# A change to a kernel

A Trainium2 kernel in Tile for eight cores. Each change is traced through the code before it is run; then its result is given, and at the end why.

## The inputs

From the reference program:

~~~python
D_MODEL = 1024
BATCH = 1
SEQ = 1024
DEPTH = 1
CTX_LEN = 256
GRID_W = 64
HEAD_DIM = 128
N_HEADS_GDN = 4
N_HEADS_RET = 4
W_GDN = N_HEADS_GDN * HEAD_DIM
W_RET = N_HEADS_RET * HEAD_DIM
MIX_WIDTH = W_GDN + W_RET
IN_COLS = 4 * W_GDN + 4 * N_HEADS_GDN + 4 * W_RET
CONV_K = 5
CHUNK = 64
D_FF = ((8 * D_MODEL + 3 * 256 - 1) // (3 * 256)) * 256
ROPE_THETA = 10000.0
ROPE_SEQ_PAIRS = 16
ROPE_ROW_PAIRS = 24
ROPE_COL_PAIRS = 24
HALF = HEAD_DIM // 2
NORM_EPS = 1e-6
kernel_name = "hybrid_gdn_retention_dit_block"
_drawn_inputs = setup_float32
def setup_float32(seed: int = 0) -> dict:
    key = jax.random.key(0)
    ks = jax.random.split(key, 19)
    f32 = jnp.float32
    def nrm(k, shape, scale):
        return scale * jax.random.normal(k, shape, f32)
    x = nrm(ks[0], (BATCH, SEQ, D_MODEL), 1.0)
    c = nrm(ks[1], (BATCH, D_MODEL), 1.0)
    ctx = nrm(ks[2], (BATCH, CTX_LEN, D_MODEL), 1.0)
    c_ctx = nrm(ks[3], (D_MODEL,), 1.0)
    ada_w = nrm(ks[4], (DEPTH, D_MODEL, 6 * D_MODEL), D_MODEL ** -0.5)
    ada_b = nrm(ks[5], (DEPTH, 6 * D_MODEL), 0.02)
    norm_mix_g = 1.0 + nrm(ks[6], (DEPTH, D_MODEL), 0.05)
    norm_ffn_g = 1.0 + nrm(ks[7], (DEPTH, D_MODEL), 0.05)
    w_in = nrm(ks[8], (DEPTH, D_MODEL, IN_COLS), D_MODEL ** -0.5)
    conv_w = nrm(ks[9], (DEPTH, CONV_K, 3 * W_GDN), CONV_K ** -0.5)
    gdn_a_log = jnp.log(jax.random.uniform(ks[10], (DEPTH, 2, N_HEADS_GDN), f32, 1.0, 16.0))
    dt = jnp.exp(jax.random.uniform(ks[11], (DEPTH, 2, N_HEADS_GDN), f32, math.log(1e-3), math.log(1e-1)))
    gdn_dt_bias = dt + jnp.log(-jnp.expm1(-dt))
    gdn_norm_g = 1.0 + nrm(ks[12], (DEPTH, HEAD_DIM), 0.05)
    heads = jnp.arange(N_HEADS_RET, dtype=f32)
    ret_decay_logit = jnp.log(2.0 ** (5.0 + heads) - 1.0) + nrm(ks[13], (DEPTH, 2, N_HEADS_RET), 0.01)
    ret_norm_g = 1.0 + nrm(ks[14], (DEPTH, HEAD_DIM), 0.05)
    w_out = nrm(ks[15], (DEPTH, MIX_WIDTH, D_MODEL), MIX_WIDTH ** -0.5)
    w_ffn_in = nrm(ks[16], (DEPTH, D_MODEL, 2 * D_FF), D_MODEL ** -0.5)
    w_ffn_out = nrm(ks[17], (DEPTH, D_FF, D_MODEL), D_FF ** -0.5)
    final_g = 1.0 + nrm(ks[18], (D_MODEL,), 0.05)
    return {"x": x, "c": c, "ctx": ctx, "c_ctx": c_ctx, "ada_w": ada_w, "ada_b": ada_b,
            "norm_mix_g": norm_mix_g, "norm_ffn_g": norm_ffn_g, "w_in": w_in, "conv_w": conv_w,
            "gdn_a_log": gdn_a_log, "gdn_dt_bias": gdn_dt_bias, "gdn_norm_g": gdn_norm_g,
            "ret_decay_logit": ret_decay_logit, "ret_norm_g": ret_norm_g, "w_out": w_out,
            "w_ffn_in": w_ffn_in, "w_ffn_out": w_ffn_out, "final_g": final_g}
def setup_float32(seed=0):
    import zlib
    import numpy as np
    out = dict(_drawn_inputs(seed))
    spreads = {}
    factors = {'gdn_norm_g': 3.69, 'ret_norm_g': 3.294}
    for name, (base, spread) in spreads.items():
        noise = np.random.default_rng([zlib.crc32(name.encode()), seed]).standard_normal(out[name].shape)
        drawn = base * np.exp(spread * noise) if base else spread * noise
        out[name] = jnp.asarray(drawn.astype(out[name].dtype))
    for name, factor in factors.items():
        out[name] = (out[name] * factor).astype(out[name].dtype)
    return out
def setup_inputs():
    return {k: jnp.asarray(v).astype(jnp.bfloat16) for k, v in setup_float32(0).items()}
~~~

## The kernel

This version passes the check below. Parts that the changes do not touch are left out, as marked.

~~~python
import contextlib
import ml_dtypes
import numpy as np
from concourse import bass, mybir
from concourse.replica_groups import PhysicalAddress, get_dma_mask_from_physical, logical_to_physical_core_id
BF = mybir.dt.bfloat16
F32 = mybir.dt.float32
U16 = mybir.dt.uint16
AF = mybir.ActivationFunctionType
ALU = mybir.AluOpType
AX = mybir.AxisListType
PSUM = bass.MemoryType.PSUM
ds = bass.ds
GROUPS = [list(range(8))]
LNEXP = "natural_log_exp_and_others"
EPS = 1e-6
# ... lines 17 to 29 left out
CONST_NAMES = ["ident", "L1f", "L2f", "L1b", "L2b", "NEGf", "NEGb", "nm16", "bm16", "mlo", "mup",
# ... lines 31 to 51 left out
    cols = [np.asarray(t[n], dtype=np.float32) for n in CONST_NAMES]
    tail = np.zeros((128, 32), np.float32)
# ... lines 54 to 68 left out
def kernel(tc, ins, outs):
    nc = tc.nc
    V, S, G, T = nc.vector, nc.scalar, nc.gpsimd, nc.tensor
    pid = nc.partition_id()
    hd = pid & 3
# ... lines 74 to 77 left out
    with tc.manual_schedule(engines={ACTE}), tc.tile_pool(name="glob", bufs=1) as gp:
        S.preload_act_table_set(LNEXP)
        w_in = ins["w_in"][0].rearrange("(k p) c -> p k c", p=128)
# ... lines 81 to 85 left out
        NCST = len(CONST_NAMES) * 128
# ... lines 87 to 90 left out
        C = {n: cst[:, i * 128:(i + 1) * 128] for i, n in enumerate(CONST_NAMES)}
        tail = cst[:, NCST:]
        ident = idt[:]
        C["ident"] = ident
        hp = gp.tile([128, 6], BF, name="hp")
        yT = gp.tile([128, 1024], BF, name="yT")
        yall = gp.tile([128, 8, 128], BF, name="yall")
        md = gp.tile([128, 48], F32, name="md")
        gb12 = gp.tile([128, 2, 1024], BF, name="gb12")
        fgb = gp.tile([128, 1024], BF, name="fgb")
        cols = gp.tile([128, 96], F32, name="cols")
        wo = gp.tile([128, 8, 1024], BF, name="wo")
        wfi = gp.tile([128, 8, 2, 2304], BF, name="wfi")
        xpp = tc.tile_pool(name="xp", bufs=1)
        xp = xpp.__enter__()
        sh = {
            "kT": xp.tile([128, 1280], BF, name="kT"),
            "vtok": xp.tile([128, 10, 128], BF, name="vtok"),
            "qT": xp.tile([128, 1024], BF, name="qT"),
            "abx": xp.tile([128, 10, 4], F32, name="abx"),
# ... lines 111 to 120 stand in the diff
        mixp = tc.tile_pool(name="mix", bufs=1)
# ... lines 122 to 127 stand in the diff
        dg = mp.tile([128, 15, 128], BF, name="dg")
        def after(dma, trig):
            tc.add_manual_dep(dma.ins, trig.ins.name, mybir.DependencyInfo(mybir.DependencyClass.Sync, mybir.DependencyReason.DATA), reason="dma turn")
            return dma
        with tc.tile_pool(name="pre", bufs=1) as pp, tc.tile_pool(name="prep", bufs=1, space=PSUM) as pps:
# ... lines 133 to 154 left out
            with tc.collective(replica_groups=GROUPS, shared_outs=[e1[:], wfi[:]], sems=3) as cc:
                def allgather(i, dst, src):
                    inc = cc.remote_dma_broadcast_einops(dst, src, remote_sem=cc.sems[i], repeat="R p f -> S p R f")
                    cc.wait_inc(cc.sems[i], inc, acquire=[dst])
# ... lines 159 to 189 left out
                for i in range(2):
# ... lines 191 to 196 left out
                    S.activation(mv[:, :, 0:32], xcp[:, 4 * i:4 * i + 4, :], AF.Copy)
                    tg = allgather(1 + i, every[i], mine[i][:])
                after(wslice(0), tg)
# ... lines 200 to 205 stand in the diff
                    V.tensor_scalar(dg[:, i, :], ident, cols[:, 66 + i:67 + i], None, ALU.mult)
                sm = pp.tile([128, 32], F32, name="sm")
                V.tensor_reduce(sm[:], e1[:].rearrange("p r f -> p f r"), AX.X, ALU.add)
# ... lines 209 to 212 left out
                for k in range(8):
                    ev = every[k // 4].rearrange("p r (k t) -> p k r t", k=4)[:, k % 4, :, :]
                    V.tensor_scalar(hT[:, k, 256:1280].rearrange("p (r t) -> p r t", r=8), ev[:, :, 32:160],
# ... lines 216 to 222 stand in the diff
                    src = logical_to_physical_core_id(arm.logical)
                    dst = logical_to_physical_core_id(arm.logical - me + (me ^ 4))
                    if (me < 4) == up:
                        pa = PhysicalAddress.from_phys(dst)
                        for i, t in items:
                            cc.remote_dma(t, t, remote_sem=cc.sems[i], pid=pa.pnc, routing_id=pa.rid,
                                          dma_engine_mask=get_dma_mask_from_physical(src, dst))
                    else:
                        cc.wait_entry_barrier(synchronizes=[t for _, t in items])
# ... lines 232 to 250 stand in the diff
                after(nc.sync.dma_start(out=wo[:, k, :], in_=ins["w_out"][0, k * 128:(k + 1) * 128, :]), tm2)
            for k in range(8):
                for u in range(2):
# ... lines 254 to 286 stand in the diff
            tgy = cc.last_trigger
        with tc.tile_pool(name="post", bufs=1, reuse_waits="tile") as pp, tc.tile_pool(name="postp", bufs=1, space=PSUM, reuse_waits="tile") as pps:
# ... lines 289 to 324 left out
            with tc.collective(replica_groups=GROUPS, shared_outs=[fall[:]], sems=1) as cc:
# ... lines 326 to 356 left out
                for arm in tc.SwitchCoreId([mybir.EngineType.Pool], n=128):
# ... lines 358 to 360 left out
                    if me:
                        pa = PhysicalAddress.from_phys(dst)
                        cc.remote_dma(fall[:, me, :], fin[:], remote_sem=cc.sems[0], pid=pa.pnc, routing_id=pa.rid,
                                      dma_engine_mask=get_dma_mask_from_physical(src, dst))
                    else:
                        cc.wait_entry_barrier(synchronizes=[fall[:]])
                        cc.wait_inc(cc.sems[0], sum(bin(get_dma_mask_from_physical(logical_to_physical_core_id(arm.logical + r), dst)).count("1") for r in range(1, 8)), acquire=[fall[:]])
            with tc.If(pid < 1):
                nc.sync.dma_start(out=out_r[:, 1:8, :], in_=fall[:, 1:8, :])
@contextlib.contextmanager
def mid_pools(tc, nmm):
# ... lines 372 to 381 stand in the diff
            for i in range(nb):
                for k in range(8):
                    T.matmul(pj[:, i, :], hT[:, k, (b0 + i) * 128:(b0 + i + 1) * 128], wsl[:, k, 256:400], start=(k == 0), stop=(k == 7))
# ... lines 385 to 390 stand in the diff
    ab = sh["abx"]
    hpf = p.tile([128, 2], F32, name="hpf")
    V.tensor_copy(hpf[:, 0:1], hp[:, d:d + 1])
    V.tensor_copy(hpf[:, 1:2], hp[:, 2 + d:3 + d])
    na = p.tile([128, 1], F32, name="na")
    S.activation(na[:], hpf[:, 0:1], AF.Exp)
    z = p.tile([128, 2, 10], F32, name="z")
    e = p.tile([128, 2, 10], F32, name="e")
    V.tensor_scalar(z[:, 0, :], ab[:, :, d], hpf[:, 1:2], None, ALU.add)
    V.tensor_scalar(z[:, 1, :], ab[:, :, 2 + d], -1.0, None, ALU.mult)
    V.scalar_tensor_tensor(e[:], z[:], -1.0, z[:], ALU.mult, ALU.min)
# ... lines 402 to 408 stand in the diff
    ident = C["ident"]
    with tc.manual_schedule(engines={mybir.EngineType.PE}), tc.tile_pool(name="gd", bufs=1, reuse_waits="tile") as p, \
            tc.tile_pool(name="gps", bufs=7, space=PSUM, reuse_waits="tile") as ps:
        def mm(shape=None, dt=F32):
            return ps.tile(shape or [128, 512], dt, name="mm", tag="mm")
        U = [p.tile([128, 1286], BF, name=f"U{j}") for j in range(3)]
# ... lines 415 to 418 left out
        spans = [(0, 256, 2), (256, 512, 260), (768, 512, 772)]
        def proj(j):
            for (t0, n, u0) in spans:
                if j == 0 and t0 == 0:
                    continue
                pj = mm()
                for k in range(8):
                    T.matmul(pj[:, :n], wsl[:, k, j * 128:(j + 1) * 128], hT[:, k, t0:t0 + n], start=(k == 0), stop=(k == 7))
                if t0 == 768:
                    V.tensor_copy(U[j][:, u0:u0 + n], pj[:, :n])
                else:
                    S.activation(U[j][:, u0:u0 + n], pj[:, :n], AF.Copy)
        def conv(j, dst, o):
            for (t0, n, u0) in spans:
                if j == 0 and t0 == 0:
                    continue
                pj = mm()
                for i in range(5):
                    T.matmul(pj[:, :n], dg[:, 5 * j + i, :], U[j][:, u0 + i - 2:u0 + i - 2 + n], start=(i == 0), stop=(i == 4))
# ... lines 438 to 444 stand in the diff
            for c0 in range(0, n, 128):
                for i in range(5):
# ... lines 447 to 460 stand in the diff
    ident = C["ident"]
    kT, qT, vtok = sh["kT"], sh["qT"], sh["vtok"]
    order = list(range(10)) if d == 0 else [1, 0] + list(range(9, 1, -1))
    groups = [order[0:4], order[4:8], order[8:10]]
# ... lines 465 to 500 stand in the diff
        l0 = 2 if gi == 0 else 0
        nl = nb - l0
        kkp = mm([128, nb, 128])
# ... lines 504 to 509 left out
        E = p.tile([128, nb, 128], BF, name=f"E{gi}")
# ... lines 511 to 522 left out
        for it in range(15):
            xp = mm([128, nb, 16])
            for i in range(nb):
                rhs = tail[:, 0:16] if it == 0 else xc[:, i, :]
                T.matmul(xp[:, i, :], a16[:, i, :], rhs, start=True, stop=True)
            xc = w.tile([128, nb, 16], BF, name="xc", tag=f"xc{gi}", bufs=2)
# ... lines 529 to 536 stand in the diff
        V.tensor_tensor(X[:].rearrange("p i (s c) -> p i s c", c=16), xc[:].unsqueeze(2).broadcast_to([128, nb, 8, 16]),
                        C["bm16"].rearrange("p (s c) -> p s c", c=16).unsqueeze(1).broadcast_to([128, nb, 8, 16]), ALU.mult)
        XT = p.tile([128, nb, 128], BF, name=f"XT{gi}")
        xtp = mm([128, nb, 128], BF)
# ... lines 541 to 546 stand in the diff
            lo = [(s + lv, s) for s in range(0, 128, 2 * lv)]
            up = [(s, s + lv) for s in range(0, 128, 2 * lv)]
            xpos, xtpos = (lo, up) if d == 0 else (up, lo)
# ... lines 550 to 569 left out
            else:
                if lv < 64:
                    for (r, c) in xpos:
                        V.tensor_copy(X[r:r + lv, :, c:c + lv], yp[r:r + lv, :, c:c + lv])
# ... lines 574 to 635 stand in the diff
    live = [True] * 3
    sg = scan()
    t = steps = 0
    while any(live):
        for gi in range(3):
            if live[gi] and t >= SKEW * gi:
                try:
                    next(gens[gi])
# ... lines 644 to 650 stand in the diff
        yield
    for _ in sg:
        yield
def gate_rows(tc, C, md, e2, cols, gb12, p, ps):
    nc = tc.nc
    V, S, G, T = nc.vector, nc.scalar, nc.gpsimd, nc.tensor
    ident = C["ident"]
    V.tensor_reduce(md[:, 16:48], e2[:].rearrange("p r f -> p f r"), AX.X, ALU.add)
    V.tensor_tensor(md[:, 16:48], md[:, 16:48], cols[:, 16:48], ALU.add)
    V.tensor_scalar(md[:, 32:40], md[:, 32:40], 1.0, None, ALU.add)
    V.tensor_tensor(md[:, 32:40], md[:, 32:40], cols[:, 56:64], ALU.mult)
    mdb = p.tile([128, 48], BF, name="mdb")
# ... lines 663 to 683 stand in the diff
    oT, ob, qT, sz = sh["oT"], sh["ob"], sh["qT"], sh["sz"]
    with tc.tile_pool(name="gn", bufs=1, reuse_waits="tile") as p, tc.tile_pool(name="gnp", bufs=1, space=PSUM, reuse_waits="tile") as ps:
# ... lines 686 to 698 stand in the diff
            V.tensor_tensor(oT[:, sl], oT[:, sl], ob[:, sl], ALU.add)
            S.activation(osq[:, sl], oT[:, sl], AF.Square)
            T.matmul(fps[h][:], C["ones"], qsq[:, sl], start=True, stop=False)
# ... lines 702 to 722 stand in the diff
                pj = mm()
                for k in range(8):
                    T.matmul(pj[:, :n], wsl[:, k, j * 128:(j + 1) * 128], hT[:, k, t0:t0 + n], start=(k == 0), stop=(k == 7))
                u = w.tile([128, 512], BF, name="ru", tag="ru")
                S.activation(u[:, :n], pj[:, :n], AF.Copy)
                rp = mm()
                T.matmul(rp[:, :n], C["rot"], u[:, :n], start=True, stop=True)
                a = w.tile([128, 512], BF, name="ra", tag="ra")
                bq = w.tile([128, 512], BF, name="rb", tag="rb")
# ... lines 732 to 856 stand in the diff
~~~

## The check

Each version is built for the chip and then run in the instruction-level simulator with its race detector on. The run must end, and the outputs must be finite and agree with the reference within bounds. A version can fail by a data race, a semaphore race, a deadlock, NaN or inf, wrong values, a read of memory that it has not written, or a refusal by the build. The simulator fills memory that was never written with NaN and refuses most reads of bytes that still belong to an earlier tile. Tile gives a tile its slot at its first write; tiles of one tag take their slots in the order in which the code first writes them, while other ready work may be reordered; a deadlock over slots is found when the kernel is built.

## Change 1, to the kernel above

~~~diff
--- before.py
+++ after.py
@@ -111,10 +111,17 @@
             "sz": xp.tile([128, 1024], BF, name="sz"),
             "ob": xp.tile([128, 1024], BF, name="ob"),
             "oT": xp.tile([128, 1024], F32, name="oT"),
-            "rq": xp.tile([128, 1280], BF, name="rq"),
-            "rk": xp.tile([128, 1280], BF, name="rk"),
             "rv": xp.tile([128, 10, 128], BF, name="rv"),
             "g2": xp.tile([128, 2, 10], F32, name="g2"),
+            "sk": xp.tile([128, 2, 10], F32, name="sk"),
+            "gb": xp.tile([128, 10], BF, name="gb"),
+            "gcs": xp.tile([128, 3, 10], F32, name="gcs"),
+            "gc": xp.tile([128, 3, 10], F32, name="gc"),
+            "lg": xp.tile([128, 2], F32, name="lg"),
+            "gch": xp.tile([128, 2], F32, name="gch"),
+            "zt": xp.tile([128, 2], F32, name="zt"),
+            "Ms": xp.tile([128, 128], BF, name="Ms"),
+            "xi": xp.tile([128, 2, 128], BF, name="xi"),
         }
         e2 = xp.tile([128, 8, 32], F32, name="e2")
         m2 = xp.tile([128, 32], F32, name="m2")
@@ -122,6 +129,7 @@
         mp = mixp.__enter__()
         hT = mp.tile([128, 8, 1280], BF, name="hT")
         wsl = mp.tile([128, 8, 528], BF, name="wsl")
+        wz = mp.tile([128, 8, 128], BF, name="wz")
         rt = mp.tile([128, 2560], BF, name="rt")
         adaw2 = mp.tile([128, 4096], BF, name="adaw2")
         csil = mp.tile([128, 2], BF, name="csil")
@@ -200,6 +208,7 @@
                 after(nc.sync.dma_start(out=cst[:], in_=consts_d[:]), tg)
                 after(nc.sync.dma_start(out=rt[:], in_=rope_d[:]), tg)
                 after(wslice(3), tg)
+                after(nc.sync.dma_start(out=wz[:], in_=w_in[:, :, ds(hd * 128 + 1536, 128)]), tg)
                 after(nc.sync.dma_start(out=adaw2[:], in_=ins["ada_w"][0, :, 2048:6144]), tg)
                 V.tensor_copy(cols[:, 0:81], pvp[:, 0:81])
                 for i in (*range(5, 15), *range(5)):
@@ -216,7 +225,7 @@
                                     smv[:, 8 + k, 0:1], smv[:, k, 0:1], ALU.mult, ALU.add)
                     S.activation(hT[:, k, 0:256].rearrange("p (r t) -> p r t", r=8), ev[:, :, 0:32], AF.Identity,
                                  scale=smv[:, 8 + k, 1:2], bias=smv[:, k, 1:2])
-        with tc.collective(replica_groups=GROUPS, shared_outs=[yall[:], sh["kT"][:], sh["vtok"][:], sh["qT"][:], sh["abx"][:], sh["ob"][:], e2[:]], sems=7) as cc:
+        with tc.collective(replica_groups=GROUPS, shared_outs=[yall[:], sh["kT"][:], sh["vtok"][:], sh["qT"][:], sh["abx"][:], sh["ob"][:], sh["sz"][:], sh["sk"][:], e2[:]], sems=9) as cc:
             def pair_send(items, up):
                 for arm in tc.SwitchCoreId([mybir.EngineType.Pool], n=128):
                     me = arm.logical % 8
@@ -232,19 +241,19 @@
                         for i, t in items:
                             cc.wait_inc(cc.sems[i], bin(get_dma_mask_from_physical(dst, src)).count("1"), acquire=[t])
             with tc.If(pid >= 4):
-                ret_gate_proj(tc, hT, wsl, hd, sh)
+                ret_gate_proj(tc, C, tail, hp, hT, wsl, hd, sh)
             pair_send([(0, sh["abx"][:])], False)
             with tc.If(pid < 4) as arm:
                 gdn_proj(tc, C, hT, wsl, dg, hp, sh)
             with arm.Else():
-                ret_proj(tc, C, hT, wsl, rt, hp, sh)
+                ret_proj(tc, C, cols, hT, wsl, wz, rt, hp, sh, wfl, yT)
             with tc.tile_pool(name="adp2", bufs=1, space=PSUM, reuse_waits="tile") as pps:
                 ad2 = pps.tile([128, 32], F32, name="ad2")
                 for n in range(32):
                     T.matmul(ad2[:, n:n + 1], adaw2[:, n * 128:(n + 1) * 128], csil[:, 0:1], start=True, stop=True)
                 tm2 = V.tensor_copy(m2[:], ad2[:])
             mixp.__exit__(None, None, None)
-            pair_send([(1, sh["kT"][:]), (2, sh["vtok"][:]), (3, sh["qT"][:])], True)
+            pair_send([(7, sh["sk"][:]), (1, sh["kT"][:]), (2, sh["vtok"][:]), (3, sh["qT"][:])], True)
             inc = cc.remote_dma_broadcast_einops(e2[:], m2[:], remote_sem=cc.sems[6], repeat="R p f -> S p R f")
             cc.wait_inc(cc.sems[6], inc, acquire=[e2[:]])
             for k in range(8):
@@ -254,33 +263,20 @@
                     after(nc.sync.dma_start(out=wfi[:, k, u, :], in_=ins["w_ffn_in"][0, k * 128:(k + 1) * 128, u * 2816:u * 2816 + 2304]), tm2)
             after(nc.sync.dma_start(out=fgb[:], in_=ins["final_g"][:].unsqueeze(0).to_broadcast([128, 1024])), tm2)
             with tc.If(pid < 4) as arm:
-                with mid_pools(tc, 4) as (p, w, ps, sc):
+                with mid_pools(tc, 5) as (p, w, ps, sc):
                     for _ in gdn_mid(tc, C, tail, hp, sh, 0, p, w, ps, sc):
                         pass
-                    for _ in gate_rows(tc, C, md, e2, cols, gb12, p, ps):
+                    gate_rows(tc, C, md, e2, cols, gb12, p, ps)
+            with arm.Else():
+                with mid_pools(tc, 5) as (p, w, ps, sc):
+                    for _ in gdn_mid(tc, C, tail, hp, sh, 1, p, w, ps, sc):
                         pass
-            with arm.Else():
-                with mid_pools(tc, 3) as (p, w, ps, sc):
-                    rm = ret_mid(tc, C, tail, hp, sh, p, w, ps, sc)
-                    for _ in range(4):
-                        next(rm)
-                    gr = gate_rows(tc, C, md, e2, cols, gb12, p, ps)
-                    ny = 0
-                    for _ in gdn_mid(tc, C, tail, hp, sh, 1, p, w, ps, sc):
-                        if 10 <= ny:
-                            next(gr, None)
-                        if ny >= 18:
-                            next(rm, None)
-                        ny += 1
-                    for _ in rm:
-                        pass
-                    for _ in gr:
-                        pass
-            pair_send([(4, sh["ob"][:])], False)
+            pair_send([(8, sh["sz"][:]), (4, sh["ob"][:])], False)
             with tc.If(pid < 4) as arm:
                 gdn_norm(tc, C, cols, sh, yT)
             with arm.Else():
-                ret_norm(tc, C, cols, sh, yT)
+                with mid_pools(tc, 5) as (p, w, ps, sc):
+                    gate_rows(tc, C, md, e2, cols, gb12, p, ps)
             xpp.__exit__(None, None, None)
             inc = cc.remote_dma_broadcast_einops(yall[:], yT[:].rearrange("p (s f) -> p s f", s=8), remote_sem=cc.sems[5], rearrange="R p S f -> S p R f")
             cc.wait_inc(cc.sems[5], inc, acquire=[yall[:]])
@@ -372,10 +368,10 @@
     with tc.tile_pool(name="md", bufs=1, reuse_waits="tile") as p, tc.tile_pool(name="mw", bufs=2, reuse_waits="tile") as w, \
             tc.tile_pool(name="mps", bufs=nmm, space=PSUM, reuse_waits="tile") as ps, tc.tile_pool(name="msc", bufs=1, space=PSUM, reuse_waits="tile") as sc:
         yield p, w, ps, sc
-def ret_gate_proj(tc, hT, wsl, hd, sh):
+def ret_gate_proj(tc, C, tail, hp, hT, wsl, hd, sh):
     nc = tc.nc
     V, S, T = nc.vector, nc.scalar, nc.tensor
-    with tc.tile_pool(name="gp0", bufs=1, space=PSUM, reuse_waits="tile") as ps:
+    with tc.tile_pool(name="gp0", bufs=1, space=PSUM, reuse_waits="tile") as ps, tc.tile_pool(name="gt0", bufs=1, reuse_waits="tile") as p:
         for b0 in range(0, 10, 3):
             nb = min(3, 10 - b0)
             pj = ps.tile([128, nb, 144], F32, name=f"abp{b0}")
@@ -385,6 +381,29 @@
             V.tensor_copy(sh["abx"][:, b0:b0 + nb, :].unsqueeze(3),
                           pj[:, :, 128:144].rearrange("p b (i h) -> p b i h", h=4)[:, :, :, ds(hd, 1)])
             S.activation(sh["rv"][:, b0:b0 + nb, :], pj[:, :, 0:128], AF.Copy)
+        lg, gch, zt, Ms, xi = sh["lg"], sh["gch"], sh["zt"], sh["Ms"], sh["xi"]
+        l2 = p.tile([128, 2], F32, name="l2")
+        V.tensor_copy(lg[:], hp[:, 4:6])
+        V.scalar_tensor_tensor(l2[:], lg[:], -1.0, lg[:], ALU.mult, ALU.min)
+        S.activation(l2[:], l2[:], AF.Exp)
+        S.activation(l2[:], l2[:], AF.Ln, bias=1.0)
+        V.scalar_tensor_tensor(lg[:], lg[:], 0.0, l2[:], ALU.min, ALU.subtract)
+        nlg = p.tile([128, 2], F32, name="nlg")
+        V.tensor_scalar(nlg[:], lg[:], -1.0, None, ALU.mult)
+        dcl = p.tile([128, 2, 128], F32, name="dcl")
+        V.tensor_scalar(dcl[:, 0, :], C["dmat"], 0.0, None, ALU.max)
+        V.tensor_scalar(dcl[:, 1, :], C["dmat"], 0.0, None, ALU.min)
+        S.activation(gch[:], lg[:], AF.Exp, scale=128.0)
+        for d in range(2):
+            S.activation(zt[:, d:d + 1], tail[:, 16 + d:17 + d], AF.Exp, scale=lg[:, d:d + 1])
+        M = p.tile([128, 2, 128], F32, name="M")
+        S.activation(M[:, 0, :], dcl[:, 0, :], AF.Exp, scale=lg[:, 0:1])
+        S.activation(M[:, 1, :], dcl[:, 1, :], AF.Exp, scale=nlg[:, 1:2])
+        V.tensor_tensor(M[:, 0, :], M[:, 0, :], C["mle"], ALU.mult)
+        V.tensor_tensor(M[:, 1, :], M[:, 1, :], C["mge"], ALU.mult)
+        V.tensor_tensor(Ms[:], M[:, 0, :], M[:, 1, :], ALU.add)
+        S.activation(xi[:, 0, :], C["rowf"], AF.Exp, scale=lg[:, 0:1])
+        S.activation(xi[:, 1, :], C["rowb"], AF.Exp, scale=lg[:, 1:2])
 def gate_scalars(tc, hp, sh, d, p):
     nc = tc.nc
     V, S = nc.vector, nc.scalar
@@ -402,7 +421,14 @@
     S.activation(e[:], e[:], AF.Exp)
     S.activation(e[:], e[:], AF.Ln, bias=1.0)
     V.scalar_tensor_tensor(sh["g2"][:], z[:], 0.0, e[:], ALU.max, ALU.add)
-    V.tensor_scalar(sh["g2"][:, 0, :], sh["g2"][:, 0, :], na[:, 0:1], -1.0, ALU.mult, ALU.mult)
+    V.tensor_scalar(sh["gb"][:], sh["g2"][:, 0, :], na[:, 0:1], -1.0, ALU.mult, ALU.mult)
+def gate_sums(tc, C, sh, d, gcp):
+    nc = tc.nc
+    V, S, T = nc.vector, nc.scalar, nc.tensor
+    L1, L2 = (C["L1f"], C["L2f"]) if d == 0 else (C["L1b"], C["L2b"])
+    for q, l in enumerate((L2, L1, C["ones"])):
+        T.matmul(gcp[:, q, :], l, sh["gb"][:], start=True, stop=True)
+    V.tensor_copy(sh["gcs"][:], gcp[:])
 def gdn_proj(tc, C, hT, wsl, dg, hp, sh):
     nc = tc.nc
     V, S, G, T = nc.vector, nc.scalar, nc.gpsimd, nc.tensor
@@ -438,7 +464,11 @@
                 S.activation(dst[:, t0 - o:t0 - o + n], pj[:, :n], AF.Silu)
         proj(1)
         proj(2)
+        gate_scalars(tc, hp, sh, 0, p)
         conv(1, sh["kT"], 0)
+        ksq = p.tile([128, 1280], BF, name="ksq")
+        for (t0, n, u0) in spans:
+            V.tensor_tensor(ksq[:, t0:t0 + n], sh["kT"][:, t0:t0 + n], sh["kT"][:, t0:t0 + n], ALU.mult)
         proj(0)
         for (t0, n, u0) in spans:
             pj = mm()
@@ -447,14 +477,16 @@
                     a = u0 + c0 + i - 2
                     T.matmul(pj[:, c0:c0 + 128], U[2][:, a:a + 128], dg[:, 10 + i, :], start=(i == 0), stop=(i == 4))
             S.activation(sh["vtok"][:, t0 // 128:(t0 + n) // 128, :], pj[:, :n], AF.Silu)
+        gate_sums(tc, C, sh, 0, mm([128, 3, 10]))
+        skp = mm([128, 10])
+        for b in range(10):
+            T.matmul(skp[:, b:b + 1], ksq[:, b * 128:(b + 1) * 128], C["ones"][:, 0:1], start=True, stop=True)
+        ssk = p.tile([128, 10], F32, name="ssk")
+        V.tensor_scalar(ssk[:], skp[:], EPS, None, ALU.add)
         conv(0, sh["qT"], 256)
         S.preload_act_table_set(LNEXP)
-        gate_scalars(tc, hp, sh, 0, p)
-        for (t0, n, u0) in spans[1:]:
-            pj = mm()
-            for k in range(8):
-                T.matmul(pj[:, :n], wsl[:, k, 400:528], hT[:, k, t0:t0 + n], start=(k == 0), stop=(k == 7))
-            V.tensor_copy(sh["sz"][:, t0 - 256:t0 - 256 + n], pj[:, :n])
+        S.activation(sh["sk"][:, 0, :], ssk[:], AF.Ln)
+        S.activation(sh["sk"][:, 1, :], sh["sk"][:, 0, :], AF.Exp, scale=0.5)
 def gdn_mid(tc, C, tail, hp, sh, d, p, w, ps, sc):
     nc = tc.nc
     V, S, G, T = nc.vector, nc.scalar, nc.gpsimd, nc.tensor
@@ -465,36 +497,20 @@
     L1, L2, NEG = (C["L1f"], C["L2f"], C["NEGf"]) if d == 0 else (C["L1b"], C["L2b"], C["NEGb"])
     def mm(shape=None, dt=F32):
         return ps.tile(shape or [128, 512], dt, name="mm", tag="mm")
-    gb = p.tile([128, 10], BF, name="gb")
-    V.tensor_copy(gb[:], sh["g2"][:, 0, :])
-    gcp = mm([128, 3, 10])
-    for q, l in enumerate((L2, L1, C["ones"])):
-        T.matmul(gcp[:, q, :], l, gb[:], start=True, stop=True)
-    S.preload_act_table_set(LNEXP)
-    ksq = p.tile([128, 1280], BF, name="ksq", tag="ksq")
-    V.tensor_tensor(ksq[:], kT[:], kT[:], ALU.mult)
-    skp = mm([128, 10])
-    for b in range(10):
-        T.matmul(skp[:, b:b + 1], ksq[:, b * 128:(b + 1) * 128], C["ones"][:, 0:1], start=True, stop=True)
-    ssk = p.tile([128, 10], F32, name="ssk")
-    V.tensor_scalar(ssk[:], skp[:], EPS, None, ALU.add)
-    nk = p.tile([128, 10], F32, name="nk")
-    S.activation(ssk[:], ssk[:], AF.Ln)
-    S.activation(nk[:], ssk[:], AF.Exp, scale=0.5)
+    gb, sk = sh["gb"], sh["sk"]
+    gc, gcs = sh["gc"], sh["gcs"]
     lb = p.tile([128, 3, 10], F32, name="lb")
-    gc = p.tile([128, 3, 10], F32, name="gc")
-    V.scalar_tensor_tensor(lb[:, 1, :], sh["g2"][:, 1, :], -1.0, ssk[:], ALU.mult, ALU.subtract)
-    V.tensor_tensor(lb[:, 0, :], lb[:, 1, :], gcp[:, 0, :], ALU.subtract)
-    V.tensor_tensor(lb[:, 2, :], lb[:, 1, :], gcp[:, 1, :], ALU.add)
-    S.activation(gc[:, 0, :], gcp[:, 0, :], AF.Exp)
-    S.activation(gc[:, 2, :], gcp[:, 2, :], AF.Exp)
+    nk = sk[:, 1, :]
+    V.scalar_tensor_tensor(lb[:, 1, :], sh["g2"][:, 1, :], -1.0, sk[:, 0, :], ALU.mult, ALU.subtract)
+    V.tensor_tensor(lb[:, 0, :], lb[:, 1, :], gcs[:, 0, :], ALU.subtract)
+    V.tensor_tensor(lb[:, 2, :], lb[:, 1, :], gcs[:, 1, :], ALU.add)
+    S.activation(gc[:, 0, :], gcs[:, 0, :], AF.Exp)
+    S.activation(gc[:, 2, :], gcs[:, 2, :], AF.Exp)
     S.activation(gc[:, 1, :], lb[:, 2, :], AF.Exp)
-    yield
-    vt = p.tile([128, 10, 128], BF, name="vt")
+    kv = p.tile([128, 10, 2, 128], BF, name="kv")
     ktok = p.tile([128, 10, 128], BF, name="ktok")
-    kg = p.tile([128, 10, 128], BF, name="kg")
     kd = p.tile([128, 10, 128], BF, name="kd")
-    W, E, NT, A16, XX, XTT, WT, PT, QD, XC, T1 = ({} for _ in range(11))
+    U, AT, PT, QM = {}, {}, {}, {}
     def prep(gi):
         bl = groups[gi]
         nb = len(bl)
@@ -529,8 +545,8 @@
             V.tensor_tensor(xc[:], xp[:], tail[:, 0:16].unsqueeze(1).broadcast_to([128, nb, 16]), ALU.add)
             if it < nb:
                 i, b = it, bl[it]
-                V.tensor_scalar(kg[:, gi * 4 + i, :], ktok[:, gi * 4 + i, :], gc[:, 0, b:b + 1], None, ALU.mult)
-                G.tensor_scalar(vt[:, gi * 4 + i, :], vtok[:, b, :], nk[:, b:b + 1], 1.0, ALU.mult, ALU.mult)
+                V.tensor_scalar(kv[:, gi * 4 + i, 1, :], ktok[:, gi * 4 + i, :], gc[:, 0, b:b + 1], None, ALU.mult)
+                G.tensor_scalar(kv[:, gi * 4 + i, 0, :], vtok[:, b, :], nk[:, b:b + 1], 1.0, ALU.mult, ALU.mult)
                 G.tensor_scalar(kd[:, gi * 4 + i, :], ktok[:, gi * 4 + i, :], gc[:, 1, b:b + 1], 1.0, ALU.mult, ALU.mult)
             yield
         X = p.tile([128, nb, 128], BF, name=f"X{gi}")
@@ -541,6 +557,23 @@
         for i in range(nb):
             T.transpose(xtp[:, i, :], X[:, i, :], ident)
         V.tensor_copy(XT[:], xtp[:])
+        yield
+        qkp = mm([128, nl, 128])
+        for i in range(l0, nb):
+            b = bl[i]
+            T.matmul(qkp[:, i - l0, :], kT[:, b * 128:(b + 1) * 128], qT[:, (b - 2) * 128:(b - 1) * 128], start=True, stop=True)
+        pt = p.tile([128, nl, 128], BF, name=f"pt{gi}")
+        V.tensor_tensor(pt[:], qkp[:], E[:, l0:nb, :], ALU.mult)
+        rp = mm([128, nl, 128])
+        for i in range(l0, nb):
+            b = bl[i]
+            T.matmul(rp[:, i - l0, :], gb[:, b:b + 1].broadcast_to([128, 128]), L2, start=True, stop=True)
+        rg = w.tile([128, nl, 128], BF, name="rg", tag="rg")
+        S.activation(rg[:], rp[:], AF.Exp)
+        qd = p.tile([128, nl, 128], BF, name=f"qd{gi}")
+        for i in range(l0, nb):
+            b = bl[i]
+            G.tensor_tensor(qd[:, i - l0, :], rg[:, i - l0, :], qT[:, (b - 2) * 128:(b - 1) * 128], ALU.mult)
         yield
         t1 = p.tile([128, nb, 128], BF, name=f"t1{gi}")
         for lv in (16, 32, 64):
@@ -574,62 +607,56 @@
                 for (r, c) in xtpos:
                     V.tensor_copy(XT[r:r + lv, :, c:c + lv], ytp[r:r + lv, :, c:c + lv])
             yield
-        wp = mm([128, nb, 128])
+        uw = p.tile([128, nb, 2, 128], BF, name=f"uw{gi}")
+        for i0 in range(0, nb, 2):
+            up = mm([128, 2, 2, 128])
+            for i in range(2):
+                T.matmul(up[:, i, :, :], XT[:, i0 + i, :], kv[:, gi * 4 + i0 + i, :, :], start=True, stop=True)
+            S.activation(uw[:, i0:i0 + 2, :, :], up[:], AF.Copy)
+        yield
+        ap = mm([128, nb, 128])
         for i in range(nb):
-            T.matmul(wp[:, i, :], kg[:, gi * 4 + i, :], XT[:, i, :], start=True, stop=True)
-        wt = p.tile([128, nb, 128], BF, name=f"wt{gi}")
-        S.activation(wt[:], wp[:], AF.Copy, scale=-1.0)
+            T.matmul(ap[:, i, :], uw[:, i, 1, :], kd[:, gi * 4 + i, :], start=True, stop=True)
+        at = p.tile([128, nb, 128], BF, name=f"at{gi}")
+        S.activation(at[:], ap[:], AF.Copy, scale=-1.0)
+        pw = mm([128, nl, 128])
+        for i in range(l0, nb):
+            T.matmul(pw[:, i - l0, :], uw[:, i, 1, :], pt[:, i - l0, :], start=True, stop=True)
+        qm = p.tile([128, nl, 128], BF, name=f"qm{gi}")
+        V.tensor_tensor(qm[:], qd[:], pw[:], ALU.subtract)
+        for i, b in enumerate(bl):
+            U[b], AT[b] = uw[:, i, 0, :], at[:, i, :]
+            if i >= l0:
+                PT[b], QM[b] = pt[:, i - l0, :], qm[:, i - l0, :]
         yield
-        qkp = mm([128, nl, 128])
-        for i in range(l0, nb):
-            b = bl[i]
-            T.matmul(qkp[:, i - l0, :], kT[:, b * 128:(b + 1) * 128], qT[:, (b - 2) * 128:(b - 1) * 128], start=True, stop=True)
-        pt = p.tile([128, nl, 128], BF, name=f"pt{gi}")
-        V.tensor_tensor(pt[:], qkp[:], E[:, l0:nb, :], ALU.mult)
-        rp = mm([128, nl, 128])
-        for i in range(l0, nb):
-            b = bl[i]
-            T.matmul(rp[:, i - l0, :], gb[:, b:b + 1].broadcast_to([128, 128]), L2, start=True, stop=True)
-        rg = w.tile([128, nl, 128], BF, name="rg", tag="rg")
-        S.activation(rg[:], rp[:], AF.Exp)
-        qd = p.tile([128, nl, 128], BF, name=f"qd{gi}")
-        for i in range(l0, nb):
-            b = bl[i]
-            G.tensor_tensor(qd[:, i - l0, :], rg[:, i - l0, :], qT[:, (b - 2) * 128:(b - 1) * 128], ALU.mult)
-        for i, b in enumerate(bl):
-            XTT[b], WT[b] = XT[:, i, :], wt[:, i, :]
-            if i >= l0:
-                PT[b], QD[b] = pt[:, i - l0, :], qd[:, i - l0, :]
-        yield
+    sbs = p.tile([128, 9, 128], BF, name="sbs")
+    dst = sh["oT"] if d == 0 else sh["ob"]
     def scan():
-        sb = s32 = None
+        s32 = None
         for step in range(10):
             b = order[step]
-            pvn = sc.tile([128, 128], F32, name="pvn", tag="pvn", bufs=1)
-            T.matmul(pvn[:], XTT[b], vt[:, step, :], start=True, stop=(step == 0))
-            if step:
-                T.matmul(pvn[:], WT[b], sb[:], start=False, stop=True)
-            vn = w.tile([128, 128], BF, name="vn", tag="vn")
-            S.activation(vn[:], pvn[:], AF.Copy)
             if step < 9:
-                psn = sc.tile([128, 128], F32, name="psn", tag="psn", bufs=1)
-                T.matmul(psn[:], kd[:, step, :], vn[:], start=True, stop=True)
-                nsb = w.tile([128, 128], BF, name="sb", tag="sb")
+                psn = sc.tile([128, 128], F32, name="psn", tag="psn", bufs=2)
+                T.matmul(psn[:], kd[:, step, :], U[b], start=True, stop=(step == 0))
+                if step:
+                    T.matmul(psn[:], AT[b], sbs[:, step - 1, :], start=False, stop=True)
                 ns32 = w.tile([128, 128], F32, name="s32", tag="s32")
                 if step == 0:
-                    V.tensor_copy(nsb[:], psn[:])
+                    V.tensor_copy(sbs[:, step, :], psn[:])
                     V.tensor_copy(ns32[:], psn[:])
                 else:
-                    V.scalar_tensor_tensor(nsb[:], s32[:], gc[:, 2, b:b + 1], psn[:], ALU.mult, ALU.add)
+                    V.scalar_tensor_tensor(sbs[:, step, :], s32[:], gc[:, 2, b:b + 1], psn[:], ALU.mult, ALU.add)
                     V.scalar_tensor_tensor(ns32[:], s32[:], gc[:, 2, b:b + 1], psn[:], ALU.mult, ALU.add)
-            if b >= 2:
-                po = sc.tile([128, 128], F32, name="po", tag="po", bufs=1)
-                T.matmul(po[:], vn[:], PT[b], start=True, stop=False)
-                T.matmul(po[:], sb[:], QD[b], start=False, stop=True)
-                dst = sh["oT"] if d == 0 else sh["ob"]
-                S.activation(dst[:, (b - 2) * 128:(b - 1) * 128], po[:], AF.Copy)
-            if step < 9:
-                sb, s32 = nsb, ns32
+                s32 = ns32
+            if step in (3, 7, 9):
+                gi = step // 4
+                bl = [x for x in groups[gi] if x >= 2]
+                bm = min(bl)
+                po = sc.tile([128, len(bl), 128], F32, name="po", tag="po", bufs=1)
+                for x in bl:
+                    T.matmul(po[:, x - bm, :], U[x], PT[x], start=True, stop=False)
+                    T.matmul(po[:, x - bm, :], sbs[:, order.index(x) - 1, :], QM[x], start=False, stop=True)
+                S.activation(dst[:, (bm - 2) * 128:(bm - 2 + len(bl)) * 128], po[:].rearrange("p b c -> p (b c)"), AF.Copy)
             yield
     SKEW = 1
     gens = [prep(gi) for gi in range(3)]
@@ -644,7 +671,7 @@
                 except StopIteration:
                     live[gi] = False
         ready = 4 * (3 if not any(live) else live.index(True))
-        if steps < min(ready, 10):
+        while steps < min(ready, 10):
             next(sg)
             steps += 1
         t += 1
@@ -663,21 +690,16 @@
     V.tensor_copy(mdb[:, 16:48], md[:, 16:48])
     mdt = p.tile([8, 2, 128], BF, name="mdt")
     dd = p.tile([8, 1024], BF, name="dd")
-    yield
     for g, o in ((0, 16), (1, 40)):
         mtp = ps.tile([8, 128], BF, name="mm", tag="mm")
         T.transpose(mtp[:], mdb[:, o:o + 8], ident)
         V.tensor_copy(mdt[:, g, :], mtp[:])
-        G.tensor_tensor(dd[:].rearrange("p (k c) -> p k c", k=8), mdt[:, g, :].unsqueeze(1).broadcast_to([8, 8, 128]),
+        V.tensor_tensor(dd[:].rearrange("p (k c) -> p k c", k=8), mdt[:, g, :].unsqueeze(1).broadcast_to([8, 8, 128]),
                         ident[0:8, 0:8].unsqueeze(2).broadcast_to([8, 8, 128]), ALU.mult)
-        yield
-        yield
-        yield
         for h in range(2):
             gp_ = ps.tile([128, 512], F32, name="mm", tag="mm")
             T.matmul(gp_[:], C["ones"][0:8, :], dd[:, h * 512:(h + 1) * 512], start=True, stop=True)
             S.activation(gb12[:, g, h * 512:(h + 1) * 512], gp_[:], AF.Copy)
-        yield
 def gdn_norm(tc, C, cols, sh, yT):
     nc = tc.nc
     V, S, G, T = nc.vector, nc.scalar, nc.gpsimd, nc.tensor
@@ -686,13 +708,9 @@
         osq = p.tile([128, 1024], BF, name="osq")
         qsq = p.tile([128, 1024], BF, name="qsq")
         ff = p.tile([128, 1024], F32, name="ff")
-        zs = p.tile([128, 1024], BF, name="zs")
         epsc = p.tile([128, 1], F32, name="epsc")
         V.memset(epsc[:], 128 * EPS * EPS)
         S.activation(qsq[:], qT[:], AF.Square, scale=float(np.sqrt(128 * EPS)))
-        S.activation(zs[:], sz[:], AF.Silu)
-        V.tensor_scalar(zs[:], zs[:], cols[:, 64:65], None, ALU.mult)
-        S.preload_act_table_set(LNEXP)
         sls = [slice(h * 512, (h + 1) * 512) for h in range(2)]
         fps = [ps.tile([128, 512], F32, name=f"fp{h}") for h in range(2)]
         for h, sl in enumerate(sls):
@@ -702,21 +720,37 @@
             T.matmul(fps[h][:], C["mean"], osq[:, sl], start=False, stop=True)
         for h, sl in enumerate(sls):
             S.activation(ff[:, sl], fps[h][:], AF.Ln, bias=epsc[:])
-            V.tensor_tensor(oT[:, sl], oT[:, sl], zs[:, sl], ALU.mult)
+            V.tensor_tensor(oT[:, sl], oT[:, sl], sz[:, sl], ALU.mult)
         for h, sl in enumerate(sls):
             S.activation(ff[:, sl], ff[:, sl], AF.Exp, scale=-0.5)
             V.tensor_tensor(yT[:, sl], ff[:, sl], oT[:, sl], ALU.mult)
-def ret_proj(tc, C, hT, wsl, rt, hp, sh):
+def ret_proj(tc, C, cols, hT, wsl, wz, rt, hp, sh, wfl, yT):
     nc = tc.nc
     V, S, G, T = nc.vector, nc.scalar, nc.gpsimd, nc.tensor
-    qT, kT, vt, sz = sh["rq"], sh["rk"], sh["rv"], sh["sz"]
+    SC = 128 ** -0.5
+    ident = C["ident"]
+    rv, gch, zt, xi, Ms = sh["rv"], sh["gch"], sh["zt"], sh["xi"], sh["Ms"]
+    off = [0]
+    def scratch(n, dt=BF):
+        m = n * (2 if dt == F32 else 1)
+        v = wfl[:, off[0]:off[0] + m]
+        off[0] += m
+        return v if dt == BF else v.bitcast(F32)
+    qT, kT = scratch(1280), scratch(1280)
+    qx = scratch(2048).rearrange("p (d b c) -> p d b c", d=2, b=8)
+    kz = scratch(2560).rearrange("p (d b c) -> p d b c", d=2, b=10)
+    P = scratch(1024).rearrange("p (b c) -> p b c", b=8)
+    Rb = scratch(2304).rearrange("p (d b c) -> p d b c", d=2, b=9)
+    ob, osq, zr = scratch(1024), scratch(1024), scratch(1024)
+    Rf = scratch(2304, F32).rearrange("p (d b c) -> p d b c", d=2, b=9)
+    oc, ff = scratch(1024, F32), scratch(1024, F32)
+    oT = sh["oT"]
     spans = [(0, 256), (256, 512), (768, 512)]
+    orders = [list(range(10)), [1, 0] + list(range(9, 1, -1))]
     with tc.tile_pool(name="rw", bufs=2, reuse_waits="tile") as w, tc.tile_pool(name="rps", bufs=7, space=PSUM, reuse_waits="tile") as ps:
         def mm(shape=None, dt=F32):
             return ps.tile(shape or [128, 512], dt, name="rmm", tag="rmm")
-        for j, dst in ((1, kT), (0, qT)):
-            if j == 0:
-                gate_scalars(tc, hp, sh, 1, w)
+        def proj(j, dst):
             for (t0, n) in spans:
                 if j == 0 and t0 == 0:
                     continue
@@ -732,125 +766,70 @@
                 V.tensor_tensor(a[:, :n], u[:, :n], rt[:, t0:t0 + n], ALU.mult)
                 V.tensor_tensor(bq[:, :n], rp[:, :n], rt[:, 1280 + t0:1280 + t0 + n], ALU.mult)
                 V.tensor_tensor(dst[:, t0:t0 + n], a[:, :n], bq[:, :n], ALU.add)
-        for (t0, n) in spans[1:]:
-            pj = mm()
-            for k in range(8):
-                T.matmul(pj[:, :n], wsl[:, k, 400:528], hT[:, k, t0:t0 + n], start=(k == 0), stop=(k == 7))
-            S.activation(sz[:, t0 - 256:t0 - 256 + n], pj[:, :n], AF.Silu)
-def ret_mid(tc, C, tail, hp, sh, p, w, ps, sc):
-    nc = tc.nc
-    V, S, G, T = nc.vector, nc.scalar, nc.gpsimd, nc.tensor
-    ident = C["ident"]
-    qT, kT, vt, oT = sh["rq"], sh["rk"], sh["rv"], sh["oT"]
-    def mm(shape=None, dt=F32):
-        return ps.tile(shape or [128, 512], dt, name="mm", tag="mm")
-    S.preload_act_table_set(LNEXP)
-    lg = p.tile([128, 2], F32, name="lg")
-    l2 = p.tile([128, 2], F32, name="l2")
-    V.tensor_copy(lg[:], hp[:, 4:6])
-    V.scalar_tensor_tensor(l2[:], lg[:], -1.0, lg[:], ALU.mult, ALU.min)
-    S.activation(l2[:], l2[:], AF.Exp)
-    S.activation(l2[:], l2[:], AF.Ln, bias=1.0)
-    V.scalar_tensor_tensor(lg[:], lg[:], 0.0, l2[:], ALU.min, ALU.subtract)
-    nlg = p.tile([128, 2], F32, name="nlg")
-    V.tensor_scalar(nlg[:], lg[:], -1.0, None, ALU.mult)
-    gch = p.tile([128, 2], F32, name="gch")
-    S.activation(gch[:], lg[:], AF.Exp, scale=128.0)
-    zt = p.tile([128, 2], F32, name="zt")
-    for d in range(2):
-        S.activation(zt[:, d:d + 1], tail[:, 16 + d:17 + d], AF.Exp, scale=lg[:, d:d + 1])
-    M = p.tile([128, 2, 128], F32, name="M")
-    dcl = p.tile([128, 2, 128], F32, name="dcl")
-    V.tensor_scalar(dcl[:, 0, :], C["dmat"], 0.0, None, ALU.max)
-    V.tensor_scalar(dcl[:, 1, :], C["dmat"], 0.0, None, ALU.min)
-    S.activation(M[:, 0, :], dcl[:, 0, :], AF.Exp, scale=lg[:, 0:1])
-    S.activation(M[:, 1, :], dcl[:, 1, :], AF.Exp, scale=nlg[:, 1:2])
-    V.tensor_tensor(M[:, 0, :], M[:, 0, :], C["mle"], ALU.mult)
-    V.tensor_tensor(M[:, 1, :], M[:, 1, :], C["mge"], ALU.mult)
-    Ms = p.tile([128, 128], BF, name="Ms")
-    V.tensor_tensor(Ms[:], M[:, 0, :], M[:, 1, :], ALU.add)
-    xi = p.tile([128, 2, 128], BF, name="xi")
-    S.activation(xi[:, 0, :], C["rowf"], AF.Exp, scale=lg[:, 0:1])
-    S.activation(xi[:, 1, :], C["rowb"], AF.Exp, scale=lg[:, 1:2])
-    yield
-    qx = p.tile([128, 2, 8, 128], BF, name="qx")
-    for d in range(2):
-        V.tensor_tensor(qx[:, d, :, :], qT[:, 256:1280].rearrange("p (b c) -> p b c", c=128),
-                        xi[:, d, :].unsqueeze(1).broadcast_to([128, 8, 128]), ALU.mult)
-    yield
-    kz = p.tile([128, 2, 10, 128], BF, name="kz")
-    for b0 in (0, 5):
-        kp = mm([128, 5, 128], BF)
-        for b in range(5):
-            T.transpose(kp[:, b, :], kT[:, (b0 + b) * 128:(b0 + b + 1) * 128], ident)
+        proj(1, kT)
+        gate_scalars(tc, hp, sh, 1, w)
+        for b0 in (0, 5):
+            kp = mm([128, 5, 128], BF)
+            for b in range(5):
+                T.transpose(kp[:, b, :], kT[:, (b0 + b) * 128:(b0 + b + 1) * 128], ident)
+            for d in range(2):
+                V.tensor_scalar(kz[:, d, b0:b0 + 5, :], kp[:], zt[:, d:d + 1], None, ALU.mult)
         for d in range(2):
-            V.tensor_scalar(kz[:, d, b0:b0 + 5, :], kp[:], zt[:, d:d + 1], None, ALU.mult)
-    yield
-    P = p.tile([128, 8, 128], BF, name="P")
-    for b0 in (0, 4):
-        qkp = mm([128, 4, 128])
-        for i in range(4):
-            b = b0 + i + 2
-            T.matmul(qkp[:, i, :], kT[:, b * 128:(b + 1) * 128], qT[:, b * 128:(b + 1) * 128], start=True, stop=True)
-        V.tensor_tensor(P[:, b0:b0 + 4, :], qkp[:], Ms[:].unsqueeze(1).broadcast_to([128, 4, 128]), ALU.mult)
-    yield
-    orders = [list(range(10)), [1, 0] + list(range(9, 1, -1))]
-    sb = [None, None]
-    s32 = [None, None]
-    done = set()
-    for step in range(10):
+            for i0 in (0, 3, 6):
+                pr = mm([128, 3, 128])
+                for i in range(3):
+                    b = orders[d][i0 + i]
+                    T.matmul(pr[:, i, :], kz[:, d, b, :], rv[:, b, :], start=True, stop=True)
+                S.activation(Rf[:, d, i0:i0 + 3, :], pr[:], AF.Copy)
+        for i in range(1, 9):
+            for d in range(2):
+                G.scalar_tensor_tensor(Rf[:, d, i, :], Rf[:, d, i - 1, :], gch[:, d:d + 1], Rf[:, d, i, :], ALU.mult, ALU.add)
+        proj(0, qT)
+        gate_sums(tc, C, sh, 1, mm([128, 3, 10]))
         for d in range(2):
-            b = orders[d][step]
-            if b >= 2:
-                po = sc.tile([128, 128], F32, name="rpo", tag="rpo", bufs=1)
-                osl = oT[:, (b - 2) * 128:(b - 1) * 128]
-                first = b not in done
-                if first:
-                    T.matmul(po[:], vt[:, b, :], P[:, b - 2, :], start=True, stop=False)
-                T.matmul(po[:], sb[d][:], qx[:, d, b - 2, :], start=not first, stop=True)
-                if first:
-                    S.activation(osl, po[:], AF.Copy)
-                else:
-                    V.tensor_tensor(osl, po[:], osl, ALU.add)
-                done.add(b)
-            if step < 9:
-                psn = sc.tile([128, 128], F32, name="rpsn", tag="rpsn", bufs=1)
-                T.matmul(psn[:], kz[:, d, b, :], vt[:, b, :], start=True, stop=True)
-                nsb = w.tile([128, 128], BF, name="rsb", tag=f"rsb{d}")
-                ns32 = w.tile([128, 128], F32, name="rs32", tag=f"rs32{d}")
-                if step == 0:
-                    V.tensor_copy(ns32[:], psn[:])
-                else:
-                    V.scalar_tensor_tensor(ns32[:], s32[d][:], gch[:, d:d + 1], psn[:], ALU.mult, ALU.add)
-                S.activation(nsb[:], ns32[:], AF.Copy)
-                sb[d], s32[d] = nsb, ns32
-            yield
-def ret_norm(tc, C, cols, sh, yT):
-    nc = tc.nc
-    V, S, G, T = nc.vector, nc.scalar, nc.gpsimd, nc.tensor
-    SC = 128 ** -0.5
-    oT, sz = sh["oT"], sh["sz"]
-    with tc.tile_pool(name="rn", bufs=1, reuse_waits="tile") as p, tc.tile_pool(name="rnp", bufs=1, space=PSUM, reuse_waits="tile") as ps:
-        ob = p.tile([128, 1024], BF, name="rob")
-        osq = p.tile([128, 1024], BF, name="rosq")
-        oc = p.tile([128, 1024], F32, name="roc")
-        ff = p.tile([128, 1024], F32, name="rff")
-        epsc = p.tile([128, 1], F32, name="repsc")
+            V.tensor_tensor(qx[:, d, :, :], qT[:, 256:1280].rearrange("p (b c) -> p b c", c=128),
+                            xi[:, d, :].unsqueeze(1).broadcast_to([128, 8, 128]), ALU.mult)
+        for b0 in (0, 4):
+            qkp = mm([128, 4, 128])
+            for i in range(4):
+                b = b0 + i + 2
+                T.matmul(qkp[:, i, :], kT[:, b * 128:(b + 1) * 128], qT[:, b * 128:(b + 1) * 128], start=True, stop=True)
+            V.tensor_tensor(P[:, b0:b0 + 4, :], qkp[:], Ms[:].unsqueeze(1).broadcast_to([128, 4, 128]), ALU.mult)
+        for wt, dst in ((wsl[:, :, 400:528], zr), (wz[:], sh["sz"][:])):
+            for (t0, n) in spans[1:]:
+                pj = mm()
+                for k in range(8):
+                    T.matmul(pj[:, :n], wt[:, k, :], hT[:, k, t0:t0 + n], start=(k == 0), stop=(k == 7))
+                S.activation(dst[:, t0 - 256:t0 - 256 + n], pj[:, :n], AF.Silu)
+        V.tensor_scalar(zr, zr, cols[:, 65:66], None, ALU.mult)
+        V.tensor_scalar(sh["sz"][:], sh["sz"][:], cols[:, 64:65], None, ALU.mult)
+        S.preload_act_table_set(LNEXP)
+        for d in range(2):
+            S.activation(Rb[:, d, :, :], Rf[:, d, :, :], AF.Copy)
+        epsc = w.tile([128, 1], F32, name="repsc")
         V.memset(epsc[:], EPS)
-        V.tensor_scalar(sz[:], sz[:], cols[:, 65:66], None, ALU.mult)
         sls = [slice(h * 512, (h + 1) * 512) for h in range(2)]
-        mps = [ps.tile([128, 512], F32, name=f"mp{h}") for h in range(2)]
-        fps = [ps.tile([128, 512], F32, name=f"fp{h}") for h in range(2)]
+        mps, fps = [], []
         for h, sl in enumerate(sls):
-            S.activation(ob[:, sl], oT[:, sl], AF.Copy, scale=SC)
+            po = mm([128, 4, 128])
+            for i in range(4):
+                b = 2 + 4 * h + i
+                T.matmul(po[:, i, :], rv[:, b, :], P[:, b - 2, :], start=True, stop=False)
+                T.matmul(po[:, i, :], Rb[:, 0, b - 1, :], qx[:, 0, b - 2, :], start=False, stop=False)
+                T.matmul(po[:, i, :], Rb[:, 1, 10 - b, :], qx[:, 1, b - 2, :], start=False, stop=True)
+            pf = po[:].rearrange("p b c -> p (b c)")
+            S.activation(ob[:, sl], pf, AF.Copy, scale=SC)
+            V.tensor_scalar(oT[:, sl], pf, SC, None, ALU.mult)
+            mps.append(mm())
             T.matmul(mps[h][:], C["mean"], ob[:, sl], start=True, stop=True)
         for h, sl in enumerate(sls):
-            V.scalar_tensor_tensor(oc[:, sl], oT[:, sl], SC, mps[h][:], ALU.mult, ALU.subtract)
+            V.tensor_tensor(oc[:, sl], oT[:, sl], mps[h][:], ALU.subtract)
             S.activation(osq[:, sl], oc[:, sl], AF.Square)
+            fps.append(mm())
             T.matmul(fps[h][:], C["mean"], osq[:, sl], start=True, stop=True)
         for h, sl in enumerate(sls):
             S.activation(ff[:, sl], fps[h][:], AF.Ln, bias=epsc[:])
-            V.tensor_tensor(oc[:, sl], oc[:, sl], sz[:, sl], ALU.mult)
+            V.tensor_tensor(oc[:, sl], oc[:, sl], zr[:, sl], ALU.mult)
         for h, sl in enumerate(sls):
             S.activation(ff[:, sl], ff[:, sl], AF.Exp, scale=-0.5)
             V.tensor_tensor(yT[:, sl], ff[:, sl], oc[:, sl], ALU.mult)
~~~

### Trace

1. Hunks in order.
 - `xp`: rq and rk leave; sk, gb, gcs, gc, lg, gch, zt, Ms, xi enter.
 - `mix`: wz [128,8,128], with one DMA from `w_in` at `hd * 128 + 1536`.
 - Collective: sz and sk become shared; `sems=9`; sends 7 and 8 added.
 - The mid phase runs `gdn_mid` on both halves with `mid_pools(tc, 5)`; `gate_rows` becomes a plain function.
 - `ret_gate_proj` takes over the decay tables; `gate_scalars` writes gb; `gate_sums` is new; `gdn_proj` computes sk.
 - `gdn_mid`: kv, uw, at, qm, sbs, and a scan that carries only the state.
 - `gdn_norm` reads a ready sz. `ret_proj` does the whole retention half in `wfl` scratch; `ret_mid` and `ret_norm` go.

2. Space. Per partition xp loses 5120 bytes and gains about 1.3 KiB; wz adds 2048, so the projection phase shrinks before the pools inside it. `gdn_proj` adds ksq, 2560, leaving it under 1 KiB up. In the mid phase mix is gone. On cores 4 to 7 qx, kz and P (11 KiB) left the pool, while kv, uw, at, qm and sbs replace vt, kg, ksq and wt for about 7 KiB more. The total cannot be formed, but the heaviest visible branch became lighter.

3. PSUM. `mid_pools(tc, 5)`: five "mm" banks, psn two, po one, eight in all, which is the bank count the Trainium skill gives on its PSUM page. `up` [128,2,2,128] F32 is 512 values, exactly a bank; po is at most [128,4,128], also one. `ret_proj` uses seven "rmm" banks, and its BF tile [128,5,128] is 1280 bytes. gp0 still has four.

4. Does the scratch fit? In BF elements: 1280+1280+2048+2560+1024+2304+3·1024 = 13568, then Rf 4608, oc 2048, ff 2048: 22272. wfi holds 8·2·2304 = 36864. Rf starts at byte 27136, a multiple of 4, so the F32 views are aligned; 4608 BF gives 2304 F32 = 2·9·128. The definition of `wfl` is in the left-out lines; its name and use suggest flat wfi.

5. Who else touches wfi? The first collective lands in it; `acquire=[dst]` orders arrival, and the reads through `every` build hT. Scratch writes come later in code on the same tile, so they wait for those reads where their bytes overlap. The weight loads `out=wfi[:, k, u, :]` also come later and wait for the scratch accesses as well as tm2. No remote write targets wfi in the second collective, whose list omits it. Closed by tile tracking.

6. New remote buffers. sk: cores 0 to 3 write it at the end of `gdn_proj`; `pair_send([(7, ...` with up=True makes `me < 4` the sender; cores 4 to 7 wait on sem 7 with acquire and then run `gdn_mid`. sz: `ret_proj` on cores 4 to 7 writes it; item 8 with up=False sends down, and `gdn_norm` on cores 0 to 3 reads it afterwards. Indices 0 to 8 fit 9, and none repeats (5 is yall, 6 is e2). Does a receiver touch its copy earlier? The old sz projection in `gdn_proj` is removed, and sk is not written on cores 4 to 7. No local access precedes arrival.

7. gate values. `gate_scalars` needs abx: local on cores 4 to 7, received through item 0 on cores 0 to 3 before `gdn_proj`. gb is `(softplus)·na·-1`, the old value rounded to BF once. `g2[:, 0, :]` stays raw; among printed lines only g2's row 1 is read later. gcs uses L2, L1, ones in the old order. sk row 0 is Ln(ssk), row 1 is exp of half of it, as ssk and nk were.

8. PE in `gdn_proj` is kept in code order. `gate_sums` waits for gb, made by VectorE and ScalarE from instructions placed right after `proj(2)`; `skp` waits for ksq, made from conv(1)'s kT. Neither depends on later PE work, and both results are evacuated by VectorE. No cycle.

9. Algebra of `gdn_mid`. up = XTᵀ[v, kg], so uw holds U and W. Old vn = U − W S. New state: kdᵀU − kdᵀW S. As stationary operand AT must be −Wᵀkd; `ap` is uw[...,1]ᵀ kd and is copied with scale −1. Output: UᵀPT + Sᵀ(QD − Wᵀ PT); `pw` is WᵀPT and qm subtracts it. Both match.

10. Scan by hand.
 - d=0, step 0: psn = kd[0]ᵀU[0], stop true, sbs[0]. Step 1 adds AT[1]·sbs[0] with stop true.
 - Step 3: gi 0, blocks 2, 3, bm 2; x=2 uses sbs[1], x=3 sbs[2]; columns 0 to 255.
 - Step 7: blocks 4 to 7. Step 9: gi 2, blocks 8, 9, sbs[7] and sbs[8], the last slot written.
 - d=1: groups [1,0,9,8], [7,6,5,4], [3,2]; step 3 has bm 8, and order.index(9)=2 gives sbs[1]. Right.
 
 `while steps < min(ready, 10)`: ready is 4 when prep 0 ends, 8, then 12, so U and AT exist for each step. uw's pair loop suits nb 4, 4, 2.

11. Could the start of po[x+1] clear the bits of x before its second matmul? The PSUM page of the Trainium skill says such a clear makes the next matmul overwrite. In code each block finishes before the next starts, and for two TensorE writes in one bank Tile keeps queue order. Thus a block's pair stays together. The same line covers the three-matmul groups in `ret_proj`.

12. Slots. s32 keeps two tiles live with bufs 2; psn alternates two; po is read by ScalarE before its next use, four steps on. rg is consumed by GpSimd before the pair is exhausted. In `ret_proj` the tail holds po, mps, po, mps, fps, fps: six of seven. No tile needs a later one of its tag to be released.

13. Retention indices. Rf[d,i] starts as kzᵀrv of orders[d][i], i 0 to 8, then Rf[i] = gch·Rf[i−1] + Rf[i]. Forward block b needs index b−1. Backward block b sits at step 11−b, needing 10−b: b=9 gives 1, b=2 gives 8. qT columns 0 to 255 are never written, but qx and P read from 256 on. rv, gch, zt, Ms and xi come from `ret_gate_proj` on the same cores. oT is F32, scaled by SC, and so is ob, so oc subtracts like from like.

14. Operand rules. `G.scalar_tensor_tensor` has only SBUF operands, and its chain stays within each partition, hence within one Q7 core. The Trainium skill does not say whether GpSimd takes this instruction. Each VectorE instruction here has at most one PSUM input: qm (pw), oc (mps), pt (qkp). Output dd moved to VectorE with both inputs at partition 0.

15. Activation tables. `ret_gate_proj` uses Exp and Ln without a preload, and `gate_scalars` now sits before Silu work; per the ScalarE page a pass puts a load before any activation that needs one. Both halves return to LNEXP before the Ln and Exp that follow.

16. `gate_rows`: all five yields are deleted, so the plain calls run its body. On cores 4 to 7 it runs after e2 has been acquired, and its reuse of dd for g=1 is a tracked write after the matmuls' reads. z columns start at 3·512 = 1536, so wz holds the right weights.

17. Nothing found fails. The riskiest new access is scratch in wfi between gather and weight load, closed by the later `nc.sync.dma_start(out=wfi[:, k, u, :]` on the same tile. Remaining risks are the GpSimd instruction, the unseen `wfl`, and extra BF rounding in W, AT and QM. The forecast is a pass.

Verdict before the run: it passes the check (chance of passing: 77 in 100).

### Result

The version was refused by the build.

~~~text
ValueError: I-972: Engine Pool is invalid for TensorScalarPtr instruction. Must be DVE. A scalar_tensor_tensor runs only on the Vector engine (DVE), and the compiler refuses the program. Use nc.vector.scalar_tensor_tensor
~~~

## Trying a fix

The message says that a scalar_tensor_tensor, which it calls a TensorScalarPtr instruction, is invalid on engine Pool and runs only on DVE. The one printed line that puts it there is `G.scalar_tensor_tensor(Rf[:, d, i, :], ...)` in `ret_proj`, where `G` is `nc.gpsimd`. Change 1 adds that line for the prefix recurrence over i from 1 to 8 and both d, 16 instructions. Step 14 checked its operands and partitions but left open whether the engine takes it. The removed `ret_mid` did the same update with `V.scalar_tensor_tensor`. A repair can issue the recurrence on VectorE, with the same operands and order. Splitting it into two GpSimd instructions would need another temporary and keep nothing more of the change. Every other printed scalar_tensor_tensor is already called through `V`.

~~~diff
--- before.py
+++ after.py
@@ -784,5 +784,5 @@
         for i in range(1, 9):
             for d in range(2):
-                G.scalar_tensor_tensor(Rf[:, d, i, :], Rf[:, d, i - 1, :], gch[:, d:d + 1], Rf[:, d, i, :], ALU.mult, ALU.add)
+                V.scalar_tensor_tensor(Rf[:, d, i, :], Rf[:, d, i - 1, :], gch[:, d:d + 1], Rf[:, d, i, :], ALU.mult, ALU.add)
         proj(0, qT)
         gate_sums(tc, C, sh, 1, mm([128, 3, 10]))
~~~

VectorE takes this instruction, all its operands are F32 in SBUF from partition 0, and the output covers exactly one input, so the refusal goes away. No tile, bank or semaphore count changes, and Tile derives the waits on the ScalarE copies into `Rf`. What remains is what the early refusal may have hidden: the scratch in `wfl`, the space total, the order of matmul groups sharing a bank of `po`, and rounding. The traced algebra holds, so a pass is likely. Chance of passing: 77 in 100.

The patched version passed the check.

The passing run confirms that the single line was the only fault the check finds in change 1. The patched version was not run on a chip. The patch cures the fault; it gives up the recurrence on GpSimd. The text before the patch says that splitting would "keep nothing more of the change". In fact a split would keep that recurrence on GpSimd, at the price of a temporary.

## Why change 1 failed

The engine alone decides: a `scalar_tensor_tensor` is legal only on the Vector engine, whatever its operands, order, slots or banks. This rule comes from the build's message. Before the change the retention recurrence ran as `V.scalar_tensor_tensor(ns32[:], s32[d][:], gch[:, d:d + 1], psn[:], ALU.mult, ALU.add)`, and issuing it through `V` is what protected it.

On a chip. The build refuses this version, so no program exists and nothing reaches a chip.

The trace in hindsight. Step 14 is where it went wrong. It reached the line, checked operand memory and partition locality, and left legality on the engine open. Step 17 listed the GpSimd instruction as a remaining risk, but the forecast was still a pass.

The printed code gave a warning: every other printed `scalar_tensor_tensor` is on `V`, including the removed recurrence, while `G` otherwise carries only `tensor_scalar` and `tensor_tensor` in the printed lines. The change of engine for one opcode was therefore new. That is strong evidence rather than proof; the rule itself had to be known. The patched version, which differs in that engine alone, passes.

Smaller corrections. Step 2 puts the gain in xp at about 1.3 KiB; the nine new tiles take 1132 bytes per partition, or 1248 when each is padded to 32 bytes. Step 6 says that cores 4 to 7 wait on semaphore 7: `cc.wait_inc` holds no engine by default, and later accesses to the acquired `sk` wait. Step 12 puts the next use of po "four steps on"; that holds from step 3 to step 7, but the third use, at step 9, comes two steps after the second. Step 17 counts W among the extra BF roundings, but the old `wt` was BF too; what is newly rounded besides AT and QM is U. None of these affects the result.

To carry over. When a change moves an operation to another engine, check that this exact instruction is legal there, not only its operands' memories; a `scalar_tensor_tensor` on `nc.gpsimd` is refused by the build. An engine question left unanswered must weigh in the forecast as an open fault.
